# A change to a kernel

A Trainium2 kernel in raw Bass. Each change is traced through the code before it is run; then its result is given, and at the end why.

## The inputs

From the reference program:

~~~python
D_MODEL = 1024
BATCH = 1
SEQ = 512
DEPTH = 1
N_HEADS = 8
HEAD_DIM = 64
ATTN_WIDTH = N_HEADS * HEAD_DIM
KV_RANK = 128
IDX_HEADS = 8
IDX_DIM = 64
TOPK_MAX = 256
Q_BLOCK = 128
CHUNK = 128
GMLP_GROUPS = 4
GMLP_GROUP_DIM = 128
GMLP_WIDTH = GMLP_GROUPS * GMLP_GROUP_DIM
NUM_BUCKETS = 32
MAX_DISTANCE = 128
N_GROUPS = 4
EXPERTS_PER_GROUP = 8
N_EXPERTS = N_GROUPS * EXPERTS_PER_GROUP
TOP_K_INNER = 2
D_FF_EXPERT = 256
EPS = 1e-6
IN_SIZES = (ATTN_WIDTH, KV_RANK, IDX_HEADS * IDX_DIM, IDX_DIM, IDX_HEADS, GMLP_WIDTH, GMLP_WIDTH, D_MODEL, D_MODEL)
IN_COLS = ATTN_WIDTH + KV_RANK + IDX_HEADS * IDX_DIM + IDX_DIM + IDX_HEADS + 2 * GMLP_WIDTH + 2 * D_MODEL
DEPTH_2 = 2
N_HEADS_2 = 16
ATTN_WIDTH_2 = N_HEADS_2 * HEAD_DIM
DILATED_PATTERNS = ((128, 1), (512, 4), (2048, 16))
N_GROUPS_2 = len(DILATED_PATTERNS)
FOX_Q_BLOCK = 128
ROT_DIM = HEAD_DIM // 4
ROPE_THETA = 500000.0
D_FF = -(-8 * D_MODEL // (3 * 256)) * 256
RMS_EPS = 1e-6
NEG_INF = -1e30
def setup_inputs(seed=0):
    out = dict(first_inputs(seed))
    for name, value in second_inputs(seed + 1).items():
        if name != "x":
            out[name + "_2"] = value
    return out
def setup_inputs(seed=0):
    import zlib
    import numpy as np
    out = dict(_drawn_inputs(seed))
    spreads = {}
    factors = {'kv_norm_g': 4.367,
     'ln_v_g': 8.0,
     'ln_v_b': 5.228,
     'b_spatial': 8.0,
     'norm1_g': 3.17,
     'router_expert_b': 2.69,
     'final_norm_g': 4.301,
     'a_norm_2': 8.0,
     'b_norm_2': 6.675,
     'final_norm_2': 7.146,
     'ffn_norm_2': 5.805}
    for name, (base, spread) in spreads.items():
        noise = np.random.default_rng([zlib.crc32(name.encode()), seed]).standard_normal(out[name].shape)
        drawn = base * np.exp(spread * noise) if base else spread * noise
        out[name] = __import__('jax').numpy.asarray(drawn.astype(out[name].dtype))
    for name, factor in factors.items():
        out[name] = (out[name] * factor).astype(out[name].dtype)
    return out
~~~

## The kernel

This version passes the check below. Parts that the changes do not touch are left out, as marked.

~~~python
import concourse.bass as bass
from concourse import mybir
from contextlib import ExitStack
F32 = mybir.dt.float32
F32R = mybir.dt.float32r
I32 = mybir.dt.int32
ALU = mybir.AluOpType
ACT = mybir.ActivationFunctionType
AXX = mybir.AxisListType.X
P = 128
T = 512
NT = T // P
D = 1024
# ... lines 14 to 17 left out
NE = 32
NG = 4
EPG = NE // NG
FE = 256
# ... lines 22 to 29 left out
R = 64
SLOTS = 50
TRIPS = SLOTS // 2 - 1
# ... lines 33 to 43 left out
C_COS = C_SLOT + R
# ... lines 45 to 59 left out
def two_blocks_kernel(nc, a):
# ... lines 61 to 81 left out
    slot_rows = small("slot_rows", [R, SLOTS], I32)
# ... lines 83 to 85 left out
    gather_rows = small("gather_rows", [R, 2], I32)
    scatter_rows = small("scatter_rows", [R, 2], I32)
# ... lines 88 to 142 left out
    both = at("both", AR + 26.75, [P, NT, NE])
# ... lines 144 to 157 left out
    row_hot = at("row_hot", AR + 88, [P, 2 * NT, R])
# ... lines 159 to 163 left out
    xg = at("xg", 29, [R, 2, D])
    xt = at("xt", AR + 24, [P, 2, KD, 2 * R], F32R)
    lower = at("lower", AR + 81, [R, 2 * FE])
    gated = at("gated", AR + 83, [R, 2 * FE])
    sg = at("sg", AR + 85, [R, FE])
    he = at("he", AR + 86, [R, FE])
    het = at("het", AR + 87, [P, 2, R])
    y_out = at("y_out", AR + 88, [R, 2, D])
# ... lines 172 to 209 left out
    bank = [ctx.enter_context(nc.psum_tensor(f"bank{i}", [P, 512], F32)) for i in range(8)]
    G = bank[0:4]
# ... lines 212 to 312 left out
    m_scat0 = sem("m_scat0")
    m_scat1 = sem("m_scat1")
# ... lines 315 to 321 left out
    m_down = sem("m_down")
    m_y = sem("m_y")
# ... lines 324 to 387 left out
    def _(sp):
        def load(n, slot, pieces):
            if not isinstance(n, int) or n >= 2:
# ... lines 391 to 434 left out
        with sp.Fori(0, 4) as i:
# ... lines 436 to 449 left out
        for half in range(2):
            for i in range(2):
                load_wide(B_WOUT + 2 * half + i, a["w_out"][0], 4 * i, 512 * half)
# ... lines 453 to 455 left out
        def slot_of(j):
            return sp.value_load(slot_expert[0:1, bass.ds(j, 1)] if not isinstance(j, int)
# ... lines 458 to 495 left out
        def next_down(j, b):
            e = slot_of(j)
            sp.wait_ge(m_down, j - 1)
            down(w_ring[b], e, m_dn[b])
        sp.wait_ge(rt_tables, 1)
        n_less = sp.value_load(trips[0:1, 1:2], min_val=NE // 2 - 1, max_val=TRIPS - 1)
        n_less2 = sp.value_load(trips[0:1, 2:3], min_val=NE // 2 - 2, max_val=TRIPS - 2)
        next_up(3, 1)
        next_up(4, 0)
        sp.wait_ge(m_down, 1)
        sp.dma_start(gw1[:, :], a["final_norm_g"].partition_broadcast(P)).then_inc(gw1_loaded, 16)
        with sp.Fori(2, n_less) as i:
# ... lines 508 to 511 left out
        next_down(2 * n_less2 + 1, 1)
        next_up(2 * n_less2 + 3, 1)
        next_down(2 * n_less2 + 2, 0)
        next_down(2 * n_less2 + 3, 1)
# ... lines 516 to 542 left out
        def ffn_loads(l):
            w_gu, w_dn = by_k(a["ffn_w_gu_2"][l]), a["ffn_w_down_2"][l]
            for r, chunks in enumerate(FF_ROUNDS):
                n0 = B_FFN[l] + FF_BLOCK[r]
                with sp.Fori(0, chunks // 2) as i:
# ... lines 548 to 553 left out
                for half in range(2):
                    for i in range(2):
                        n = n0 + chunks + 2 * half + i
# ... lines 557 to 559 left out
                        load(n, n % 2, [(dst[:, k:k + kn // 2, :],
                                         src[:, k0 + k:k0 + k + kn // 2, 512 * half:512 * half + 512])
# ... lines 562 to 576 left out
        for kh in range(2):
            for half in range(2):
                load_wide(B_BOUT + 2 * kh + half, a["b_w_out_2"][0], 4 * kh, 512 * half)
# ... lines 580 to 585 left out
    def _(pe):
        def phase_mark():
            pe.drain().then_inc(phase_done, 1)
# ... lines 589 to 627 left out
        def by_rows(n, mov_k, act, k0, kn, outs, free, done, start, stop, order=0):
            block_ready(n)
            wh, wl = weights(n % 2, mov_k)
            for t in range(NT):
                if start and free is not None:
# ... lines 633 to 649 left out
        def tall(n, j0, before=None):
# ... lines 651 to 704 left out
        with pe.Fori(0, 2) as it:
# ... lines 706 to 815 left out
        def rows_out(n0, act, out, free, before=None):
            for half in range(2):
                for kh in range(2):
                    if before and half == 0:
                        before(kh)
                    def wait_free(t):
                        if half:
# ... lines 823 to 825 left out
                    by_rows(n0 + 2 * half + kh, 4, act, 4 * kh, 4, G, wait_free, out, kh == 0, kh == 1)
# ... lines 827 to 844 left out
        for c in range(2 * NT):
            last = pe.matmul(SB[0][0:R, 0:SLOTS], row_hot[:, c, :], slot_hot[:, c, :], start=(c == 0), stop=(c == 2 * NT - 1))
# ... lines 847 to 849 left out
        def rows_come(b, uses):
            pe.wait_ge(m_gath[b], 16 * uses)
        def turn_rows(j, b):
            for k in range(KD):
                last = pe.transpose(TB[b][:, k * R:(k + 1) * R], xg[:, b, k * P:(k + 1) * P], ident[0:R, 0:R])
            last.then_inc(m_turned, 1)
        def turn_he():
            for c in range(2):
                last = pe.transpose(SB[0][:, c * R:(c + 1) * R], he[:, c * P:(c + 1) * P], ident[0:R, 0:R])
            last.then_inc(m_he_turned, 1)
        def up(j, b, before):
            pe.wait_ge(m_xt, j + 1)
            pe.wait_ge(m_high, 2 * j + 2)
            for k in range(KD):
                if k == KD - 1 and before is not None:
                    pe.wait_ge(m_he, before + 1)
                pe.matmul(G[b][:, :], xt[:, b, k, :], up_high[:, b, k, :], start=(k == 0), stop=False)
            if before is not None:
# ... lines 868 to 872 left out
        def down(j, b, uses, come=None):
            pe.wait_ge(m_het, j + 1)
            if isinstance(j, int) and j == 0:
                pe.wait_ge(m_first, 48)
                w = w_first[:, 2, :].rearrange("p (k n) -> p k n", k=2)
            else:
                pe.wait_ge(m_dn[b], 16 * uses)
                w = w_ring[b][:, 2, :].rearrange("p (k n) -> p k n", k=2)
            pe.wait_ge(m_y, j + 1)
            for c in range(2):
                for half in range(2):
                    if come and c + half == 2:
                        come()
                    last = pe.matmul(G[2 + half][0:R, :], het[:, c, :], w[:, c, 512 * half:512 * half + 512],
                                     start=(c == 0), stop=(c == 1))
            last.then_inc(m_down, 1)
        n_trips = pe.value_load(trips[0:1, 0:1], min_val=NE // 2, max_val=TRIPS)
# ... lines 890 to 897 left out
        with pe.Fori(1, n_trips) as i:
# ... lines 899 to 904 left out
        pe.wait_ge(m_he, 2 * n_trips)
        pe.matmul(SB[1][0:R, 0:R], ident[:, 0:R], ident[:, 0:R], start=True, stop=True)
        turn_he()
        down(2 * n_trips - 1, 1, n_trips)
# ... lines 909 to 1015 left out
        def swiglu(l):
            for r, chunks in enumerate(FF_ROUNDS):
# ... lines 1018 to 1053 left out
                with pe.Fori(1, chunks // 2) as i:
                    up(i, False)
                for half in range(2):
                    outs = bank[4:8] if half == 0 else bank[0:4]
                    for i in range(2):
                        n = n0 + chunks + 2 * half + i
                        kn = min(4, chunks - 4 * i)
                        if half == 0:
# ... lines 1062 to 1151 left out
    def _(act):
        def phase_mark():
            act.drain().then_inc(phase_done, 1)
# ... lines 1155 to 1157 left out
        def split_high(n, slot, uses):
            act.wait_ge(raw_loaded[slot], 32 * uses)
            act.activation(w_high[:, slot, :], raw[:, slot, :], ACT.Copy).then_inc(high_done, 1)
# ... lines 1161 to 1173 left out
        def turned_high(dst, scale=None):
# ... lines 1175 to 1177 left out
            kw = {} if scale is None else {"scale": scale}
            act.activation(dst, TB[m % 2][:, :], ACT.Copy, **kw).then_inc(turn_high, 1)
        def turned_norm(g):
            for c in range(KD):
                turned_high(h_high[:, c, :], None if g is None else gcol[:, g, c:c + 1])
# ... lines 1183 to 1204 left out
        for i in range(2):
            for m in range(2):
                take(4 + 2 * i + m, qT[:, 2 * i + m, :], ACT.Copy)
            ahead(B_Q + i)
        chunk[0] += 2
        for i in range(2):
            for m in range(2):
                take(8 + 2 * i + m, qiT[:, 2 * i + m, :], ACT.Copy)
# ... lines 1213 to 1232 left out
        with act.Fori(0, 2) as it:
# ... lines 1234 to 1237 left out
                    act.activation(gates[:, bass.ds(4 * it + 2 * c + m, 1), :],
                                   G[j % 4][:, :].rearrange("p (o n) -> p o n", o=1), ACT.Sigmoid)\
                       .then_inc(in_evac, 1)
                n = B_GATES + c
                split_high(None, n % 2, (n + 2) // 2 + 1 + it)
        act.wait_ge(ln_var, 1)
        act.activation(rms[:, :], msq[:, :], ACT.Sqrt).then_inc(ln_root, 1)
        for m in range(4):
            act.wait_ge(kv_out, m + 1)
            act.activation(KT[:, m, :], G[m][:, :], ACT.Copy).then_inc(kv_copied, 1)
        phase_end(1)
        for t in range(NT):
            act.wait_ge(kv_out, 5 + t)
            act.activation(V[:, t, :], G[t][:, :], ACT.Copy).then_inc(kv_copied, 1)
        def attend(base, sc_, pt_, deep, empty, plan, blocks):
            def copy(u):
                k = (u // HH + 1) * P
                act.wait_ge(at_turned, base + u + 1)
                act.activation(pt_[:, u % deep, 0:k], T3[u % deep][:, 0:k], ACT.Copy).then_inc(at_copied, 1)
            def unit(u):
                k = (u // HH + 1) * P
                act.wait_ge(at_max, base + u + 1)
                act.activation(sc_[:, u % 3, 0:k], sc_[:, u % 3, 0:k], ACT.Exp, bias=nmx[:, u:u + 1],
                               accum_out=rsum[:, u:u + 1]).then_inc(at_prob, 1)
                if u:
                    copy(u - 1)
            u = 0
            for i, after in enumerate(plan):
                unit(u)
                empty(i)
                unit(u + 1)
                blocks(i)
                for u in range(u + 2, u + after):
                    unit(u)
                u = sum(plan[:i + 1])
            while u < NT * HH:
                unit(u)
                u += 1
            copy(NT * HH - 1)
        def take_gate(i):
            act.wait_ge(in_out, 28 + i + 1)
            act.activation(gates[:, 8 + i, :], G[2 + i % 2][:, :], ACT.Copy).then_inc(in_evac, 1)
        def gate_blocks(i):
            if i % 2:
                ahead(B_GATES + 4 + i // 2)
        attend(0, sc, PT, 2, take_gate, GATE_UNITS, gate_blocks)
        act.wait_ge(in_evac, 32)
        for i in range(0, 8, 4):
            act.activation(gates[:, 8 + i:12 + i, :], gates[:, 8 + i:12 + i, :], ACT.Sigmoid)
        for m in range(4):
            turned_high(h_high[:, m, :])
        phase_end(2)
        for b in range(4):
            act.wait_ge(pj_out, 4 * (b + 1))
            ahead(B_PROJ + b)
            if b % 2:
                for m in range(4):
                    c = 4 * (b // 2) + m
                    act.wait_ge(pj_sum, c + 1)
                    act.activation(merged_high[:, c, :], gates[:, c, :], ACT.Copy).then_inc(pj_high, 1)
        phase_mark()
        def rows_ahead(n0, out, free, r, more=True):
            for half in range(2):
                half_read()
                if more or half == 0:
                    ahead(n0 + 2 * half)
                if half == 0:
                    act.wait_ge(out, 4)
                    ahead(n0 + 1)
            for t in range(NT):
                norm_tile(NT * r + t, t, free, NT + t + 1)
            if more:
                act.wait_ge(out, 8)
                ahead(n0 + 3)
        rows_ahead(B_WOUT, wo_out, wo_free, 1, False)
        phase_end(4)
        act.wait_ge(rt_loaded, 64)
        act.activation(rt_split[:, :, 0:36], rt_raw[:, :, :], ACT.Copy).then_inc(rt_high_done, 1)
        turned_norm(None)
        act.wait_ge(rt_exp_in, 1)
# ... lines 1318 to 1323 stand in the diff
               .then_inc(m_het, 1)
        def up_part(ring, b, q):
            act.activation(up_high[:, b, :, FE * q:FE * q + FE], ring[:, q, :].rearrange("p (k n) -> p k n", k=KD),
                           ACT.Copy).then_inc(m_high, 1)
        def up_next(j, b, uses, q):
            act.wait_ge(m_up[b][q], 16 * uses)
            if q == 0 and (not isinstance(j, int) or j >= 2):
                act.wait_ge(m_gu, j - 1)
            up_part(w_ring[b], b, q)
        def rows_high(j, b):
            act.wait_ge(m_turned, j + 1)
            if not isinstance(j, int) or j >= 2:
                act.wait_ge(m_gu, j - 1)
            act.activation(xt[:, b, :, 0:R], TB[b][:, :].rearrange("p (k n) -> p k n", k=KD), ACT.Copy)\
               .then_inc(m_xt_high, 1)
        def gate(j, b):
            act.wait_ge(m_gu, j + 1)
            if not isinstance(j, int) or j >= 1:
                act.wait_ge(m_gated, 2 * j)
            act.activation(lower[:, :], G[b][R:2 * R, :], ACT.Copy).then_inc(m_lower, 1)
            act.wait_ge(m_gated, 2 * j + 1)
            act.activation(sg[:, :], gated[:, 0:FE], ACT.Silu).then_inc(m_silu, 1)
        act.wait_ge(m_first, 48)
        for q in range(2):
            up_part(w_first, 0, q)
        for q in range(2):
            up_next(1, 1, 1, q)
# ... lines 1351 to 1373 stand in the diff
        for i, (second, t) in enumerate(TWO_NORMS):
            if second:
                norm_tile(2 * NT + i, t, nm_rows, 2 * NT + TWO_NORMS.index((0, t)) + 1)
            else:
                norm_tile(2 * NT + i, t, y_summed, t + 1)
        phase_end(7)
        turned_norm(2)
        phase_mark()
        def empty_group(v, i):
            kind, t = divmod(i, NT)
            n, m = B_DIL + (3 * v + kind) * 2, 12 * v + i
            if t == NT - 1:
                half_read()
                ahead(n)
            act.wait_ge(dl_out, m + 1)
            dst = dV[:, v % 2, t, :] if kind == 2 else qk[:, 4 * kind + t, :]
            act.activation(dst, G[2 + m % 2][:, :], ACT.Copy).then_inc(dl_evac, 1)
        def next_block(v, i):
            if i % NT == NT - 1:
                ahead(B_DIL + (3 * v + i // NT) * 2 + 1)
        for i in range(12):
            empty_group(0, i)
            next_block(0, i)
        unit0 = 32
        for v in range(6):
            g = v % 3
            chunk[0] += 8
            hu = 2 if g == 0 else 4
            w = T // hu
            per_tile = HH // hu
            units = NT * per_tile
            def copy(u):
                act.wait_ge(at_turned, unit0 + u + 1)
                act.activation(dPT[:, u % 3, :], TB[u % 2][:, :], ACT.Copy).then_inc(at_copied, 1)
            def unit(u):
                act.wait_ge(at_max, unit0 + u + 1)
                for e in range(hu):
                    col = HH * (u // per_tile) + first_head(u % per_tile, hu) + 2 * e
                    last = act.activation(dsc[:, u % 3, e * w:(e + 1) * w], dsc[:, u % 3, e * w:(e + 1) * w],
                                          ACT.Exp, bias=nmx[:, col:col + 1], accum_out=rsum[:, col:col + 1])
                last.then_inc(at_prob, 1)
                if u:
                    copy(u - 1)
            u = 0
            if v < 5:
                for i in range(12):
                    for c in range(max(units_after(v)[i], 1)):
                        if units_after(v)[i]:
                            unit(u)
                            u += 1
                        if c == 0:
                            empty_group(v + 1, i)
                        if c == min(1, units_after(v)[i] - 1) or units_after(v)[i] == 0:
                            next_block(v + 1, i)
            while u < units:
                unit(u)
                u += 1
            copy(units - 1)
            act.wait_ge(at_prob, unit0 + units)
            if v:
                act.wait_ge(dl_lse_stored, 16 * v)
            act.activation(lse[:, :, :], rsum[:, :].rearrange("p (t h) -> p t h", h=HH), ACT.Ln).then_inc(dl_ln, 1)
            unit0 += units
        phase_end(9)
        act.wait_ge(mg_exp_in, 1)
        act.activation(lse3[:, :, :, :], lse3[:, :, :, :], ACT.Exp).then_inc(mg_exp, 1)
        for c in range(KD):
            turned_high(h_high[:, c, :])
        rows_ahead(B_AOUT, ao_out, ao_free, 4)
        phase_end(10)
        def swiglu(l):
            for r, chunks in enumerate(FF_ROUNDS):
                n0 = B_FFN[l] + FF_BLOCK[r]
                f0 = 22 * l + FF_CHUNK[r]
                with act.Fori(0, chunks // 2) as i:
                    for c in range(2):
                        f = f0 + c + 2 * i
                        act.wait_ge(ff_out, f + 1)
                        act.activation(silu[:, c, :], G[2 * c][:, :], ACT.Silu).then_inc(ff_silu, 1)
                        split_high(None, (n0 + c) % 2, (n0 + c + 2) // 2 + 1 + i)
                        act.wait_ge(ff_mul, f + 1)
                        act.activation(act_high[:, bass.ds(c + 2 * i, 1), :],
                                       gu[:, c, :].rearrange("p (o n) -> p o n", o=1), ACT.Copy).then_inc(ff_high, 1)
                for half in range(2):
                    n = n0 + chunks + 2 * half
                    half_read()
                    ahead(n)
                    if r == 2 and half:
                        for t in range(NT):
                            norm_tile(NT * (5 + 2 * l) + t, t, ff_down_free, (3 * l + r) * 8 + 4 + t + 1)
                    act.wait_ge(ff_down_out, (3 * l + r) * 8 + 4 * (half + 1))
# ... lines 1465 to 1469 left out
        act.activation(fw_split[:, :, 0:16], fw_raw[:, :, :], ACT.Copy).then_inc(fo_high, 1)
# ... lines 1471 to 1475 left out
        def empty_fox(hf, i):
# ... lines 1477 to 1483 left out
            if kind == 0:
                act.activation(dst, G[2 + j % 2][:, :], ACT.Copy, scale=SCALE).then_inc(fo_evac, 1)
            else:
                act.activation(dst, G[2 + j % 2][:, :], ACT.Copy).then_inc(fo_evac, 1)
# ... lines 1488 to 1517 left out
    def _(dve):
        def phase_mark():
            dve.drain().then_inc(phase_done, 1)
# ... lines 1521 to 1536 left out
        def turned_low(dst, high, scale=None):
# ... lines 1538 to 1541 left out
            if scale is None:
# ... lines 1543 to 1552 left out
        def norm_tile(q, t, dst, wide=None, turned=False):
# ... lines 1554 to 1557 left out
            if wide is None:
# ... lines 1559 to 1569 left out
        def turned_norm(g):
            for c in range(KD):
                turned_low(h_low[:, c, :], h_high[:, c, :], None if g is None else gcol[:, g, c:c + 1])
# ... lines 1573 to 1715 left out
        def onto_x(out, free, r, wide=None):
            for half in range(2):
                for t in range(NT):
                    dve.wait_ge(out, 4 * half + t + 1)
                    x = X[:, t, 512 * half:512 * half + 512]
                    add(x, G[t][:, :], x).then_inc(free, 1)
                    if half:
                        norm_tile(NT * r + t, t, xn, wide, wide is not None)
# ... lines 1724 to 1777 left out
                              in1=up_high[:, b, :, FE * q:FE * q + FE].bitcast(F32),
                              op=ALU.subtract).then_inc(m_low, 1)
        for q in range(2):
            dve.wait_ge(m_high, q + 1)
            up_part(w_first, 0, q)
        dve.wait_ge(rows_stored, 32)
        dve.wait_ge(rt_cum, 1)
        dve.tensor_copy(cum[:, :, :], SB[0][:, 0:NT * NE].rearrange("p (t e) -> p t e", e=NE))
        step(dve.tensor_copy(cnt[:, :], SB[1][:, 0:NE]))
        step(dve.tensor_scalar(ntile[:, :], cnt[:, :], float(R), None, ALU.is_gt))
        for q in range(2, T // R):
            step(dve.scalar_tensor_tensor(out=ntile[:, :], in0=cnt[:, :], scalar=float(q * R), in1=ntile[:, :],
                                          op0=ALU.is_gt, op1=ALU.add))
        step(dve.tensor_copy(scan[:, 0, :], ntile[:, :]))
        w, cur = 1, 0
        while w < NE:
            dve.tensor_copy(scan[:, 1 - cur, 0:w], scan[:, cur, 0:w])
            step(add(scan[:, 1 - cur, w:NE], scan[:, cur, w:NE], scan[:, cur, 0:NE - w]))
            w, cur = 2 * w, 1 - cur
        ends, starts = scan[:, cur, :], scan[:, 1 - cur, :]
        step(sub(starts, ends, ntile[:, :]))
        slots = cst[:, C_SLOT:C_SLOT + NE]
        step(dve.scalar_tensor_tensor(out=starts, in0=starts, scalar=float(NE - 1), in1=slots,
                                      op0=ALU.add, op1=ALU.subtract))
        over, cut, own = rv[:, 0:2, :], rv[:, 3:5, :], rv[:, 6:8, :]
        for k in range(2):
            step(mul(r2[:, :, :], pick[:, k, :, :], cum[:, :, :]))
            step(reduce(posf[:, k, :], r2[:, :, :], ALU.add))
            step(mul(r2[:, :, :], pick[:, k, :, :], starts.unsqueeze(1).broadcast_to([P, NT, NE])))
            step(reduce(rv[:, k, :], r2[:, :, :], ALU.add))
            step(mul(r2[:, :, :], pick[:, k, :, :], slots.unsqueeze(1).broadcast_to([P, NT, NE])))
            step(reduce(rv[:, 6 + k, :], r2[:, :, :], ALU.add))
        step(dve.tensor_scalar(cut, posf[:, :, :], float(R), None, ALU.is_ge))
        step(mul(over, over, cut))
        for q in range(2, T // R):
            step(dve.scalar_tensor_tensor(out=cut, in0=posf[:, :, :], scalar=float(q * R), in1=cut,
                                          op0=ALU.is_ge, op1=ALU.add))
        step(dve.scalar_tensor_tensor(out=row_of[:, :, :], in0=cut, scalar=float(-R), in1=posf[:, :, :],
                                      op0=ALU.mult, op1=ALU.add))
        step(add(posf[:, :, :], own, over))
        step(add(posf[:, :, :], posf[:, :, :], cut))
        dve.wait_ge(vec_loaded, 16 * 8)
        step(dve.tensor_scalar(id_less[:, :], ids[:, :], float(-OOB), None, ALU.add))
        for c in range(2 * NT):
            dve.tensor_scalar(row_hot[:, c, :], cst[:, C_SLOT:C_SLOT + R], row_of[:, c // NT, c % NT:c % NT + 1],
                              id_less[:, c:c + 1], ALU.is_equal, ALU.mult)
        dve.tensor_tensor(out=slot_hot[:, :, :],
                          in0=cst[:, C_SLOT:C_SLOT + SLOTS].unsqueeze(1).broadcast_to([P, 2 * NT, SLOTS]),
                          in1=posf[:, :, :].rearrange("p k t -> p (k t)").unsqueeze(2).broadcast_to([P, 2 * NT, SLOTS]),
                          op=ALU.is_equal).then_inc(rt_hot, 1)
        step(dve.tensor_tensor(out=slotf[:, :, :], in0=ends[0:1, :].unsqueeze(1).broadcast_to([1, SLOTS - NE, NE]),
                               in1=cst[0:1, C_SLOT:C_SLOT + SLOTS - NE].unsqueeze(2).broadcast_to([1, SLOTS - NE, NE]),
                               op=ALU.is_le))
        dve.wait_ge(rt_list, 1)
        dve.tensor_scalar(slot_rows[:, :], SB[0][0:R, 0:SLOTS], float(OOB), None, ALU.add).then_inc(rt_slots, 1)
        dve.tensor_copy(slote[:, 0:NE], cst[0:1, C_SLOT:C_SLOT + NE])
        step(reduce(slote[:, NE:SLOTS], slotf[:, :, :], ALU.add))
        step(dve.tensor_scalar(slot_expert[:, :], slote[:, :], float(NE - 1), None, ALU.min))
        step(dve.tensor_scalar(cnt[0:1, 0:1], ends[0:1, NE - 1:NE], float(NE), None, ALU.add))
        step(dve.tensor_scalar(slote[:, 0:TRIPS], cst[0:1, C_SLOT:C_SLOT + 2 * TRIPS:2], cnt[0:1, 0:1], None,
                               ALU.is_lt))
        step(reduce(posf[0:1, 0, 0:1], slote[:, 0:TRIPS], ALU.add))
        step(dve.tensor_scalar(posf[0:1, 0, 1:2], posf[0:1, 0, 0:1], -1.0, None, ALU.add))
        step(dve.tensor_scalar(posf[0:1, 0, 2:3], posf[0:1, 0, 0:1], -2.0, None, ALU.add))
        dve.tensor_copy(trips[:, 0:3], posf[0:1, 0, 0:3]).then_inc(rt_tables, 1)
        phase_end(5)
        m_scat = [m_scat0, m_scat1]
        m_gath = [m_gath0, m_gath1]
        def rows(j, b):
            dve.wait_ge(m_xt_high, j + 1)
            sub(xt[:, b, :, R:2 * R], TB[b][:, :].rearrange("p (k n) -> p k n", k=KD),
                xt[:, b, :, 0:R].bitcast(F32)).then_inc(m_xt, 1)
        def inner(j, b):
            dve.wait_ge(m_lower, j + 1)
            for q in range(2):
                half = slice(FE * q, FE * q + FE)
                add(gated[:, half], lower[:, half], G[b][0:R, half]).then_inc(m_gated, 1)
            dve.wait_ge(m_silu, j + 1)
            dve.wait_ge(m_gated, 2 * j + 2)
            mul(he[:, :], sg[:, :], gated[:, FE:2 * FE]).then_inc(m_he, 1)
# ... lines 1858 to 1896 stand in the diff
            dve.wait_ge(m_gath[b], 16 * n_trips + 16)
            dve.tensor_copy(xg[:, b, 0:1], G[2][0:R, 0:1])
        phase_end(6)
        dve.wait_ge(gw1_loaded, 16)
        def combine(t):
            dve.wait_ge(tile_loaded[t], 48)
            step(dve.scalar_tensor_tensor(out=X[:, t, :], in0=y_in[:, 0, t, :], scalar=gate_w[:, 0, t:t + 1],
                                          in1=X[:, t, :], op0=ALU.mult, op1=ALU.add))
            dve.scalar_tensor_tensor(out=X[:, t, :], in0=y_in[:, 1, t, :], scalar=gate_w[:, 1, t:t + 1],
                                     in1=X[:, t, :], op0=ALU.mult, op1=ALU.add).then_inc(y_summed, 1)
        combine(0)
        for i, (second, t) in enumerate(TWO_NORMS):
            if second:
                norm_tile(2 * NT + i, t, xn)
            else:
                if t + 1 < NT:
                    combine(t + 1)
                dve.wait_ge(y_summed, t + 1)
                norm_tile(2 * NT + i, t, X, gw1)
        phase_end(7)
        turned_norm(2)
        phase_mark()
        stored = [dl_stored0, dl_stored1]
        def rotate(v):
            order = min(v % 3, 1)
            dve.wait_ge(dl_evac, 12 * v + 8)
            qv = qk[:, :, :].rearrange("p a (h d) -> p a h d", h=HH)
            x1, x2 = qv[:, :, :, 0:8], qv[:, :, :, 8:16]
            cos = cst[:, C_COS + 64 * order:C_COS + 64 * order + 64].rearrange("p (a f) -> p a f", f=8)\
                .unsqueeze(2).broadcast_to([P, 8, 8, 8])
            sin = cst[:, C_SIN + 64 * order:C_SIN + 64 * order + 64].rearrange("p (a f) -> p a f", f=8)\
                .unsqueeze(2).broadcast_to([P, 8, 8, 8])
            mul(rot[:, 0], x1, cos)
            mul(rot[:, 1], x2, sin)
            mul(rot[:, 2], x2, cos)
            step(mul(rot[:, 3], x1, sin))
            sub(x1, rot[:, 0], rot[:, 1])
            add(x2, rot[:, 2], rot[:, 3]).then_inc(dl_rot, 1)
        rotate(0)
        unit0 = 32
        for v in range(6):
            g = v % 3
            for m in range(8):
                src = turned_chunk()
                dst = dqT[:, m, :] if m < 4 else dkT[:, m - 4, :]
                dve.tensor_copy(dst, src[:, :]).then_inc(turn_free, 1)
            hu = 2 if g == 0 else 4
            w = T // hu
            per_tile = HH // hu
            units = NT * per_tile
            def tile_end(t):
                dve.wait_ge(at_out, NT * (v + 1) + t + 1)
                step(dve.reciprocal(rinv[:, HH * t:HH * t + HH], rsum[:, HH * t:HH * t + HH]))
                if g and v > 1:
                    dve.wait_ge(stored[t % 2], 32 * (v - (v + 2) // 3))
                out = o_st[:, t, :] if g else xn[:, t, HALF * (v // 3):HALF * (v // 3) + HALF]
                mul(out.rearrange("p (h d) -> p h d", h=HH),
                    G[t % 2][:, :].rearrange("p (h d) -> p h d", h=HH),
                    rinv[:, HH * t:HH * t + HH].unsqueeze(2).broadcast_to([P, HH, DH])).then_inc(at_done, 1)
            for u in range(units):
                t = u // per_tile
                if g == 0:
                    m0 = C_CAUSAL + 3 * P if t else C_NONE
                else:
                    m0 = C_CAUSAL + 3 * P if g == 1 else C_CLASS
                dve.wait_ge(at_scores, unit0 + u + 1)
                if u >= 3:
                    dve.wait_ge(at_turned, unit0 + u - 2)
                view = dsc[:, u % 3, :].rearrange("p (e w) -> p e w", e=hu)
                dve.scalar_tensor_tensor(out=view, in0=SB[u % 2][:, :].rearrange("p (e w) -> p e w", e=hu),
                                         scalar=SCALE, in1=cst[:, m0:m0 + w].unsqueeze(1).broadcast_to([P, hu, w]),
                                         op0=ALU.mult, op1=ALU.add).then_inc(at_read, 1)
                dve.wait_ge(at_read, unit0 + u + 1)
                c0 = HH * t + first_head(u % per_tile, hu)
                cols = slice(c0, c0 + 2 * hu - 1, 2)
                step(dve.tensor_reduce(out=mx[:, cols], in_=view, axis=AXX, op=ALU.max))
                dve.tensor_scalar(nmx[:, cols], mx[:, cols], -1.0, None, ALU.mult)\
                   .then_inc(at_max, 1)
                if u % per_tile == 1 and t:
                    tile_end(t - 1)
# ... lines 1977 to 2011 left out
        def swiglu(l):
            for r, chunks in enumerate(FF_ROUNDS):
                f0 = 22 * l + FF_CHUNK[r]
                with dve.Fori(0, chunks // 2) as i:
# ... lines 2016 to 2022 left out
                for half in range(2):
                    outs = bank[4:8] if half == 0 else bank[0:4]
                    for t in range(NT):
                        dve.wait_ge(ff_down_out, (3 * l + r) * 8 + 4 * half + t + 1)
                        x = X[:, t, 512 * half:512 * half + 512]
                        add(x, outs[t][:, :], x).then_inc(ff_down_free, 1)
                        if r == 2 and half:
# ... lines 2030 to 2092 left out
    def _(pool):
# ... lines 2094 to 2097 left out
        def split_pairs(n0, pairs):
            with pool.Fori(0, pairs) as i:
# ... lines 2100 to 2106 left out
        m_scat = [m_scat0, m_scat1]
        pool.wait_ge(rt_slots, 1)
        pool.wait_ge(rows_stored, 32)
        def column(j):
            return slot_rows[:, j:j + 1] if isinstance(j, int) else slot_rows[:, bass.ds(j, 1)]
# ... lines 2112 to 2117 left out
        def scatter(j, b, copies):
            pool.tensor_copy(scatter_rows[:, b:b + 1], column(j)).then_inc(m_idx, 1)
            pool.wait_ge(m_idx, copies)
            pool.indirect_dma_start(out=d_y, out_offset=bass.IndirectOffsetOnAxis(ap=scatter_rows[:, b:b + 1], axis=0),
                                    in_=y_out[:, b, :], in_offset=None,
                                    bounds_check=2 * T - 1 + j, oob_is_err=False).then_inc(m_scat[b], 16)
        def step(j, b, first=False):
            pool.wait_ge(m_turned, j + 1)
            gather(j + 2, b, 2 * j + (4 if first else 3))
            if not first:
                pool.wait_ge(m_y, j + 1)
# ... lines 2129 to 2132 left out
        n_trips = pool.value_load(trips[0:1, 0:1], min_val=NE // 2, max_val=TRIPS)
        step(0, 0, True)
        step(1, 1)
        with pool.Fori(1, n_trips) as i:
            step(2 * i, 0)
            step(2 * i + 1, 1)
        pool.wait_ge(m_y, 2 * n_trips + 1)
        scatter(2 * n_trips - 1, 1, 4 * n_trips + 3)
# ... lines 2141 to 2167 left out
def _tables():
# ... lines 2169 to 2184 left out
    tab[:, C_SLOT:C_SLOT + R] = np.arange(R)
# ... lines 2186 to 2215 left out
~~~

## The check

Each version is built for the chip and then run in the instruction-level simulator with its race detector on. The run must end, and the outputs must be finite and agree with the reference within bounds. A version can fail by a data race, a semaphore race, a deadlock, NaN or inf, wrong values, a read of memory that it has not written, or a refusal by the build. The simulator fills memory that was never written with NaN and refuses most reads of bytes that still belong to an earlier tile. The race detector takes semaphore waits and drains, with what follows from them, as order. Queue order serves between TensorE's matmuls and transposes, except in the row-tile case below; on another engine it does not order a compute instruction's write after an earlier compute instruction's read, whatever the distance. It also counts as data races, when nothing orders them, two engines on one PSUM bank and 32-partition quadrant, reads included; two matmuls from different row tiles of one tiling mode into one bank and quadrant; and two Pool instructions in which different Q7 cores both read or both write the same 16 partitions, the cores being counted from each operand's start partition. A wait on an engine's compute instruction covers its earlier compute instructions. Most reads of SBUF or PSUM bytes last written under another tensor's name are refused, padding included.

## Change 1, to the kernel above

~~~diff
--- before.py
+++ after.py
@@ -1318,6 +1318,7 @@
         act.activation(el[:, :, 0:NG], el[:, :, 0:NG], ACT.Exp).then_inc(rt_exp, 1)
         act.wait_ge(rt_e2_in, 1)
         act.activation(rv[:, 5, :], rv[:, 5, :], ACT.Exp).then_inc(rt_e2, 1)
+        m_scat = [m_scat0, m_scat1]
         def turned_he(j):
             act.wait_ge(m_he_turned, j + 1)
             act.activation(het[:, :, :], SB[0][:, 0:2 * R].rearrange("p (c n) -> p c n", c=2), ACT.Copy)\
@@ -1351,23 +1352,38 @@
         phase_end(5)
         n_less = act.value_load(trips[0:1, 1:2], min_val=NE // 2 - 1, max_val=TRIPS - 1)
         n_less2 = act.value_load(trips[0:1, 2:3], min_val=NE // 2 - 2, max_val=TRIPS - 2)
-        def period(j, b, uses):
+        def out(j, b, i):
+            act.wait_ge(m_down, j + 1)
+            if not isinstance(i, int) or i:
+                act.wait_ge(m_scat[b], 16 * i)
+            for half in range(2):
+                last = act.activation(y_out[:, b, 512 * half:512 * half + 512], G[2 + half][0:R, :], ACT.Copy)
+            last.then_inc(m_y, 1)
+        def period(j, b, uses, i=None):
             gate(j - 1, 1 - b)
+            if i is not None:
+                out(j - 2, b, i)
             up_next(j + 1, 1 - b, uses, 0)
             rows_high(j + 1, 1 - b)
             turned_he(j - 1)
             up_next(j + 1, 1 - b, uses, 1)
+        act.drain().then_inc(m_y, 1)
         rows_high(0, 0)
         rows_high(1, 1)
         period(1, 1, 1)
-        with act.Fori(1, n_less) as i:
-            period(2 * i, 0, i + 1)
-            period(2 * i + 1, 1, i + 1)
-        period(2 * n_less2 + 2, 0, n_less2 + 2)
+        period(2, 0, 2, 0)
+        period(3, 1, 2, 0)
+        with act.Fori(2, n_less) as i:
+            period(2 * i, 0, i + 1, i - 1)
+            period(2 * i + 1, 1, i + 1, i - 1)
+        period(2 * n_less2 + 2, 0, n_less2 + 2, n_less2)
         gate(2 * n_less2 + 2, 0)
         turned_he(2 * n_less2 + 2)
+        out(2 * n_less2 + 1, 1, n_less2)
         gate(2 * n_less2 + 3, 1)
         turned_he(2 * n_less2 + 3)
+        out(2 * n_less2 + 2, 0, n_less)
+        out(2 * n_less2 + 3, 1, n_less)
         phase_end(6)
         split_high(B_DIL, B_DIL % 2, B_DIL // 2 + 1)
         split_high(B_DIL + 1, (B_DIL + 1) % 2, (B_DIL + 1) // 2 + 1)
@@ -1858,39 +1874,25 @@
         def up_next(j, b, q):
             dve.wait_ge(m_high, 2 * j + q + 1)
             up_part(w_ring[b], b, q)
-        def out(j, b, i):
-            dve.wait_ge(m_down, j + 1)
-            if not isinstance(i, int) or i:
-                dve.wait_ge(m_scat[b], 16 * i)
-            dve.tensor_copy(y_out[:, b, 0:512], G[2][0:R, :])
-            dve.tensor_copy(y_out[:, b, 512:1024], G[3][0:R, :]).then_inc(m_y, 1)
-        def period(j, b, i=None):
+        def period(j, b):
             inner(j - 1, 1 - b)
-            if i is not None:
-                out(j - 2, b, i)
             up_next(j + 1, 1 - b, 0)
             rows(j + 1, 1 - b)
             up_next(j + 1, 1 - b, 1)
         n_trips = dve.value_load(trips[0:1, 0:1], min_val=NE // 2, max_val=TRIPS)
         n_less = dve.value_load(trips[0:1, 1:2], min_val=NE // 2 - 1, max_val=TRIPS - 1)
         n_less2 = dve.value_load(trips[0:1, 2:3], min_val=NE // 2 - 2, max_val=TRIPS - 2)
-        dve.drain().then_inc(m_y, 1)
         up_next(1, 1, 0)
         up_next(1, 1, 1)
         rows(0, 0)
         rows(1, 1)
         period(1, 1)
-        period(2, 0, 0)
-        period(3, 1, 0)
-        with dve.Fori(2, n_less) as i:
-            period(2 * i, 0, i - 1)
-            period(2 * i + 1, 1, i - 1)
-        period(2 * n_less2 + 2, 0, n_less2)
+        with dve.Fori(1, n_less) as i:
+            period(2 * i, 0)
+            period(2 * i + 1, 1)
+        period(2 * n_less2 + 2, 0)
         inner(2 * n_less2 + 2, 0)
-        out(2 * n_less2 + 1, 1, n_less2)
         inner(2 * n_less2 + 3, 1)
-        out(2 * n_less2 + 2, 0, n_less)
-        out(2 * n_less2 + 3, 1, n_less)
         for b in range(2):
             dve.wait_ge(m_scat[b], 16 * n_trips)
             dve.tensor_copy(y_out[:, b, 0:1], G[2][0:R, 0:1])
~~~

### Trace

1. The hunks in order:
 - ACT setup: adds the Python list `m_scat = [m_scat0, m_scat1]`.
 - ACT expert phase: adds `out(j, b, i)`, which reads `G[2]`/`G[3]` partitions 0:64, writes `y_out[:, b, :]`, waits on `m_down` and `m_scat[b]`, and increments `m_y`. `period` takes an `i`, an ACT drain increments `m_y`, two periods are peeled, the Fori starts at 2, and the three last outs go in the tail.
 - DVE expert phase: removes `out`, its calls and the DVE drain on `m_y`. The Fori starts at 1. The tail loop that reads `G[2]` and writes `y_out[:, b, 0:1]` stays.

2. Operands. `act.activation(y_out[:, b, 512 * half:512 * half + 512], G[2 + half][0:R, :], ACT.Copy)` reads 64 partitions of one fp32 bank and writes 64 partitions of SBUF. The Trainium skill's PSUM page allows ScalarE to read PSUM. `G[2]` and `G[3]` are written by `down` before `m_down`, and both copies together cover all 1024 columns of a `y_out` half. This closes.

3. Counts on `m_scat`. Write n = n_trips, so n_less = n-1 and n_less2 = n-2. A slot j uses b = j % 2, and j // 2 scatters of that half precede it.
 - First: `period(2, 0, 2, 0)` gives out(0,0,0), and `period(3, 1, 2, 0)` gives out(1,1,0). Neither waits on a scatter.
 - Middle, i=2: out(2,0,1) waits for 16, and out(3,1,1) for 16. Right.
 - Last, with n=16: n_less2=14. `period(30, 0, 16, 14)` gives out(28,0,14); then out(29,1,14), out(30,0,15) and out(31,1,15). Each equals j // 2. Every slot 0..31 appears once. The Fori of i=2..14 covers outs 2..27.
 The `uses` argument of the peeled periods is 2, which equals i+1 at i=1. This closes.

4. Counts on `m_y`. The ACT drain gives 1 and each out gives 1 more, all in ACT order. `down(j)` waits on `m_y` at j+1, meaning outs 0..j-1 are complete. Pool's `step(j)` waits for the same value, and the final scatter waits for 2n+1. Only ACT increments it, by the drain and then by activations, so no alternative increments can meet a wait. The increment is on the second activation, and a wait on it covers the first. This closes.

5. Does the extra wait in ACT's `period` close a cycle? In period j, ACT now waits for `m_down` at j-1 (slot j-2) before `up_next(j+1)`, `rows_high(j+1)` and `turned_he(j-1)`.
 - `down(j-2)` needs `m_het` at j-1, which is `turned_he(j-2)`, issued in period j-1.
 - It needs `m_y` at j-1, which is out(j-3), also issued earlier.
 - PE's main loop order is in lines left out. Formerly DVE waited for the same `m_down` before its `up_next(j+1)` and `rows(j+1)`, so `down(j-2)` cannot sit behind the matmuls that need those low parts.
 - Could `down(j-2)` sit behind something that only ACT's period j supplies? `turned_he(j-1)` supplies `m_het` at j, which only `down(j-1)` waits for in the printed lines. PE's intervening order is not printed, so this remains a small uncertainty.
 - At the end, `turned_he(2 * n_less2 + 2)` precedes out(2n-3), which precedes gate(2n-1). DVE's `inner(2n-1)` waits for `m_lower` and `m_silu` from that gate only. No printed cycle appears.

6. Write reuse of `y_out`. ACT's out(j,b) waits until the previous scatter of half b has finished reading, by the counts in step 3. `row_hot` at `AR + 88` overlays `y_out`; its reader is the PE routing matmul. DVE waits for `rt_list` before writing `slot_rows`, and both DVE and ACT reach `phase_end(5)` before the expert loop. The body of `phase_end` is left out, but DVE's own rt work cites that PE result. Nothing in the change points to a fault here.

7. PSUM between the loops. While ACT reads `G[2]`/`G[3]`, DVE reads `G[b]` with b 0 or 1, `TB` and no bank 2 or 3 in `inner`, `rows` and `up_part`. PE's next `down` waits for `m_y`. This closes for the loop body.

8. The tail of DVE is the place left standing:
 `dve.wait_ge(m_scat[b], 16 * n_trips)` then `dve.tensor_copy(y_out[:, b, 0:1], G[2][0:R, 0:1])`.
 Formerly DVE had run `out(2 * n_less2 + 3, 1, n_less)` itself just before. That out waited for `m_down` at 2n, so the last `down` was complete and DVE's own reads of `G[2]` were the only other ones. Does the wait on `m_scat[0]` still imply this?

9. Which scatter takes `m_scat[0]` to 16n? The index counts settle the hidden lines: `step(j)`, after the first, has its gather at 2j+3 copies. The final scatter(2n-1) has 4n+3, and gather(2n+1) of `step(2n-1)` has 4n+1, so exactly one scatter, at 4n+2, lies in `step(2n-1, 1)` after `pool.wait_ge(m_y, j + 1)`. By the final `scatter(2 * n_trips - 1, 1, ...)`, it is slot 2n-2, on half 0. It needs `m_y` at 2n: out(2n-2,0) done.
 With n=16: ACT issues out(30,0,15), `m_y` becomes 32, Pool scatters slot 30, and `m_scat[0]` becomes 256.

10. What else starts from `m_y` = 32? PE's `down(31, 1, 16)` waits for `m_y` at 32, then writes `G[2][0:R, :]` and `G[3][0:R, :]`. ACT's out(31,1,15) then reads `G[2][0:R, :]`. Both follow the same value that released Pool.
 DVE at b=0 has behind it only `inner(31)` and `m_scat[0]` at 256. `inner(31)` ends with `m_he`, before PE turns slot 31 and long before `m_down` reaches 32. The `m_scat[0]` wait gives out(30), not `down(31)` and not out(31). The following `m_gath[b]` wait concerns gathers and comes after the read of `G[2]` in any case.

11. So DVE's read of `G[2][0:64, 0:1]` at b=0 is unordered against PE's eight-bit-flagged bank write in `down(31)` and against ACT's read in out(31). Correction of wording: `down(31)` writes with plain start/stop matmuls, two of them into `G[2]`. All three accesses are in one bank and in quadrants 0 and 1. The Trainium skill's PSUM page says any two of TensorE, ScalarE and VectorE on one bank and quadrant must be kept apart, reads against reads included. The scatter's DMA time may put the read later on a clock, but no semaphore states it.

12. The b=1 pass is sound for this bank: `m_scat[1]` at 16n follows scatter(2n-1), which waits for `m_y` at 2n+1, hence after out(31). The write `y_out[:, 1, 0:1]` follows that scatter's read. For b=0 the write to `y_out[:, 0, 0:1]` follows its scatter too. Only the `G[2]` operand at b=0 is exposed.

13. Weighing. Counts, operands and loop coverage of the moved `out` hold. The possible cycle in step 5 rests on unprinted PE order and is unlikely. The certain fault is the DVE read of `G[2]` after `m_scat[0]`, which lost the order that DVE's own final outs gave it. The forecast is a data race on PSUM bank 2, between DVE's tail copy and PE's last `down` or ACT's last `out`.

Verdict before the run: it fails with a data race (chance of passing: 7 in 100).

### Result

The version failed with a data race.

~~~text
PsumBankConflict: PSUM bank conflict (core 0): DVE READ(bank2) and the earlier PE WRITE(bank2) both use PSUM bank 2, partitions 0-31, and nothing orders them: the earlier instruction is PE instruction #2768 and engine DVE is only synchronized with PE instructions through #2767.
Prior Instruction I-3180 :  PE Matmult wait:S[m_y]>=R[PE_tmp_3169] out=[dt.float32@bank2_set:[[512, 64], [1, 512]]] in=[dt.float32@w_ring1_137_set+4096:[[6144, 128], [1, 512]], dt.float32@het_146_set:[[128, 128], [1, 64]]] start_tensor_calc=True stop_tensor_calc=False tile_size=(128, 64) tile_position=(0, 0) 
Current Instruction I-14233 : DVE TensorCopy wait:S[m_scat0]>=R[DVE_tmp_14230] out=[dt.float32@y_out_147_set:[[2048, 64], [1, 1]]] in=[dt.float32@bank2_set:[[512, 64], [1, 1]]] 
~~~

## Trying a fix

Steps 8 to 11 found this. PE #2768 (I-3180), reading `w_ring1`, is `down(2n-1)`'s first `G[2]` write; DVE's I-14233, after `m_scat0`, is the b=0 tail copy, ordered through #2767 only. DVE needs the final `m_y`, 2n+1, before both passes.

~~~diff
--- before.py
+++ after.py
@@ -1894,4 +1894,5 @@
         inner(2 * n_less2 + 2, 0)
         inner(2 * n_less2 + 3, 1)
+        dve.wait_ge(m_y, 2 * n_trips + 1)
         for b in range(2):
             dve.wait_ge(m_scat[b], 16 * n_trips)
~~~

The drain and 2n outs bring `m_y` to exactly 2n+1. The last increment follows ACT's last reads of banks 2 and 3, which follow the final `m_down`, so all the tail's `G[2]` reads become ordered. No cycle arises: the last `inner` precedes the wait, and no out needs the tail. Pool already waits for that count. A fault in a later phase, hidden until now, is the remaining risk; it looks small. Chance of passing: 90 in 100.

The patched version passed the check.

The run confirms the fix, in the simulator only and not on a chip. It cures the fault: every tail read of `G[2]` now follows ACT's last out, and the move to ACT stays whole. Only b=0 lacked the order, as step 12 shows: b=1 has it through `m_scat[1]`, and it runs after b=0 on DVE. The overlap that the wait takes from the b=0 tail copies, with the last `down` and out on bank 2, is the fault itself. The printed lines show no second place to mend.

## Why change 1 failed

Two engines on one PSUM bank and quadrant need an order between them, reads included; the Trainium skill's PSUM page and the check both say so. Before the change, DVE's own last `out` waited for `m_down` at 2·n_trips, and the tail copy inherited that order. The move took the wait to ACT. On a chip an overlap raises `PSUM_COLLISION` and can corrupt reads, ACT's included. Whether the scatter's latency hides it is not run.

The trace in hindsight. Steps 8 to 11 decided it, and their arithmetic for n=16 recounts: 16 scatters of half 0 give 256, and `m_y` at 32 covers the drain and outs 0 to 30. Step 9's place for slot 2n−2's scatter is inferred from copy counts around left-out lines, so it is likely rather than read.

Step 11's "eight-bit-flagged bank write" is false: the message shows dt.float32 operands with start set. The step corrected the phrase itself.

Step 5's cycle rested on unprinted PE order and step 6 on the unprinted `phase_end`; the patched version keeps both and passes, which closes both for the checker. Step 11's second pair, ACT's last read, was open by the same waits, though the message names only PE's write; the repair orders it too. The trace left out a second exposed read at b=0: `dve.tensor_copy(xg[:, b, 0:1], G[2][0:R, 0:1])` stands after the `m_gath[b]` wait, which counts gathers and so does not order it after the last `down` or out. The same repair orders it.

To carry over. When a block moves to another engine, list the waits that leave with it and check each later access on the old engine that relied on them; here a wait on one half's scatter did not cover the other half's last matmul into the shared bank.
